# FNet, differential-attention, recurrent and mixture-of-experts layers over latent tokens

A Trainium2 kernel in raw Bass, and a series of changes to it. Each change is traced through the code, then its result is given.

The kernel builds one instruction list per engine; `op` records an instruction, with a semaphore increment and a returned `Tok` unless `inc=False`, and `wait` turns such tokens into waits on an engine's list. Weights stream through a ring of SBUF slots on the Sync queue, and most large products run as three float32r matmuls over high and low halves, those of the activations made by `pair_of` and `norm`. There are eight PSUM banks; `take_bank` hands out those in `avail` in rotation, skipping held ones, and `free[b]` holds the token of the last reader of a bank. Attention runs 16 jobs, 8 heads by 2 query tiles: `scores` fills a probability buffer, `turn` transposes it, and `values` multiplies by V, with `wq_ok`, `pb_ok` and `wt_ok` guarding reuse. Large tiles are taken with `own` and released with `give_back`, and lists from `everything()` order the first writes into reused memory.

## The inputs

The reference program's inputs, by name, type and shape:

~~~text
x: float32 [1, 256, 1024]
c: float32 [1, 1024]
ctx: float32 [1, 256, 1024]
c_ctx: float32 [1024]
w_ada: float32 [2, 1024, 6144]
b_ada: float32 [2, 6144]
norm_gain: float32 [2, 2, 1024]
ffn_w_in: float32 [2, 1024, 5632]
ffn_w_out: float32 [2, 2816, 1024]
fnet_w_out: float32 [1, 1024, 1024]
fnet_b_out: float32 [1, 1024]
diff_w_in: float32 [1, 1024, 3072]
diff_q_gain: float32 [1, 2, 64]
diff_k_gain: float32 [1, 2, 64]
diff_lambda: float32 [1, 4, 64]
diff_subln_gain: float32 [1, 128]
diff_w_out: float32 [1, 1024, 1024]
hgrn_w_in: float32 [0, 1024, 5120]
hgrn_lower_bound: float32 [2, 2, 1024]
hgrn_norm_gain: float32 [0, 128]
hgrn_w_out: float32 [0, 1024, 1024]
gqa_w_in: float32 [0, 1024, 1536]
gqa_q_gain: float32 [0, 128]
gqa_k_gain: float32 [0, 128]
gqa_w_out: float32 [0, 1024, 1024]
c_2: float32 [1, 1024]
w_ada_2: float32 [1, 1024, 6144]
b_ada_2: float32 [1, 6144]
g_mix_2: float32 [1, 1024]
g_ffn_2: float32 [1, 1024]
g_final_2: float32 [1024]
w_in_2: float32 [1, 1024, 2576]
conv_w_2: float32 [1, 4, 512]
conv_b_2: float32 [1, 512]
lru_wr_2: float32 [1, 8, 64, 64]
lru_br_2: float32 [1, 512]
lru_wi_2: float32 [1, 8, 64, 64]
lru_bi_2: float32 [1, 512]
lru_lambda_2: float32 [1, 512]
gla_wa2_2: float32 [1, 16, 256]
gla_ba_2: float32 [1, 256]
gla_gnorm_2: float32 [1, 128]
w_out_2: float32 [1, 1024, 1024]
w_coarse_2: float32 [1, 1024, 4]
b_coarse_2: float32 [1, 4]
w_fine_2: float32 [1, 1024, 32]
b_fine_2: float32 [1, 32]
w_gate_2: float32 [1, 32, 1024, 512]
w_up_2: float32 [1, 32, 1024, 512]
w_down_2: float32 [1, 32, 512, 1024]
~~~

## The kernel

This version passes the check below. Parts that the changes do not touch are left out, as marked.

~~~python
import math
from contextlib import ExitStack
import numpy as np
import concourse.bass as bass
from concourse import mybir
F32 = mybir.dt.float32
F32R = mybir.dt.float32r
I32 = mybir.dt.int32
U32 = mybir.dt.uint32
ALU = mybir.AluOpType
ACT = mybir.ActivationFunctionType
AX = mybir.AxisListType.X
P = 128
D = 1024
KC = 8
L = 256
L2 = 512
DFF = 2816
FC = DFF // P
NE = 32
EPS = 1e-6
LAM_INIT = 0.8 - 0.6 * math.exp(-0.3 * 1)
BW = 2048
RING = 4
RING2 = 8
SLOTS = 64
NBLK = 72 + 2 * (22 + 12) + 4 + 12 + 4 + 10 + 4 + 6 * NE
COLS = [("ada0", 48), ("ada1", 48), ("ada2", 48), ("ng", 32), ("fb", 8), ("gmix", 8), ("gffn", 8),
        ("gfin", 8), ("cw", 16), ("cb", 4), ("br", 4), ("bi", 4), ("lam", 4), ("gba", 2), ("gn", 1),
        ("qg", 1), ("kg", 1), ("sg", 1), ("cond0", 16), ("cond2", 8)]
CAT = {}
NCOL = 0
for _n, _k in COLS:
    CAT[_n] = (NCOL, NCOL + _k)
    NCOL += _k
CONS = [("ident", 128), ("cos", 512), ("sin", 512),
        ("perm", 128), ("bd64", 128), ("ones", 128), ("causal", 128), ("iota", 8), ("slot", 64), ("tri", 128), ("sel", 2)]
KAT = {}
NCON = 0
for _n, _k in CONS:
    KAT[_n] = (NCON, NCON + _k)
    NCON += _k
FOUR = [("cdsd", 256), ("cl", 512), ("nsl", 512)]
FAT = {"cdsd": (0, 256), "cl": (256, 768), "nsl": (768, 1280)}
ROWS = [("lamrow", 256), ("rbias", 36)]
WTAIL = [("wrt", KC * 36), ("wlr", KC * 16), ("wr", 512), ("wi", 512)]
SMALL = ROWS + WTAIL
SAT = {}
NSM = 0
# ... lines 50 to 53 left out
    def __init__(self, sem, val):
        self.sem = sem
        self.val = val
class Eng:
    def __init__(self, sem):
        self.sem = sem
        self.n = 0
        self.q = []
        self.seen = {}
    def wait(self, *toks):
        for t in toks:
            if t is None:
                continue
            if isinstance(t, (list, tuple)):
                self.wait(*t)
                continue
            if self.seen.get(t.sem.name, 0) >= t.val:
                continue
            self.seen[t.sem.name] = t.val
            self.q.append(lambda e, t=t: e.wait_ge(t.sem, t.val))
    def op(self, fn, deps, inc=True):
        self.wait(*deps)
        if not inc:
            self.q.append(lambda e: fn(e))
            return None
        self.n += 1
        self.q.append(lambda e: fn(e).then_inc(self.sem, 1))
        return Tok(self.sem, self.n)
    def now(self):
        return Tok(self.sem, self.n) if self.n else None
    def run(self, e):
        for f in self.q:
            f(e)
    def tt(self, out, a, b, op, *deps):
        return self.op(lambda e: e.tensor_tensor(out, a, b, op), deps)
    def ts(self, out, a, s1, op0, *deps):
        return self.op(lambda e: e.tensor_scalar(out, a, s1, None, op0), deps)
    def ts2(self, out, a, s1, op0, s2, op1, *deps):
        return self.op(lambda e: e.tensor_scalar(out, a, s1, s2, op0, op1), deps)
    def stt(self, out, a, s, op0, b, op1, *deps):
        return self.op(lambda e: e.scalar_tensor_tensor(out, a, s, b, op0, op1), deps)
    def cp(self, out, a, *deps):
        return self.op(lambda e: e.tensor_copy(out, a), deps)
    def memset(self, out, v, *deps):
        return self.op(lambda e: e.memset(out, v), deps)
    def red(self, out, a, op, *deps):
        return self.op(lambda e: e.tensor_reduce(out, a, AX, op), deps)
    def recip(self, out, a, *deps):
        return self.op(lambda e: e.reciprocal(out, a), deps)
    def act(self, out, a, f, *deps, bias=0.0, scale=1.0, acc=None):
        if acc is not None:
            return self.op(lambda e: e.activation(out, a, f, bias=bias, scale=scale, accum_out=acc), deps)
        return self.op(lambda e: e.activation(out, a, f, bias=bias, scale=scale), deps)
    def mm(self, out, lhsT, rhs, start, stop, *deps, inc=False, skip=False):
        return self.op(lambda e: e.matmul(out, lhsT, rhs, start=start, stop=stop, skip_group_check=skip),
                       deps, inc)
    def tr(self, out, a, ident, *deps, inc=False):
        return self.op(lambda e: e.transpose(out, a, ident), deps, inc)
def program(nc, wblk, cols_d, cons_d, small_d, wa2_d, xin_d, dft_d, out_d):
    ctx = ExitStack()
    with ctx:
        def sb(name, shape, dt=F32):
            return ctx.enter_context(nc.sbuf_tensor(name, shape, dt))
        def sem(name):
            return ctx.enter_context(nc.semaphore(name))
        T = Eng(sem("s_pe"))
        V = Eng(sem("s_dve"))
        A = Eng(sem("s_act"))
        G = Eng(sem("s_pool"))
        S = Eng(sem("s_sp"))
# ... lines 124 to 140 left out
        def own(name, shape, dt=F32):
            g = nc.sbuf_tensor(name, shape, dt)
            held_mem.append(g)
            return g.__enter__()
        def give_back(keep=0):
            while len(held_mem) > keep:
                held_mem.pop().__exit__(None, None, None)
# ... lines 148 to 150 left out
        U = own("U", [P, 4, KC, 256])
# ... lines 152 to 154 left out
        def flatten(v):
            return v.rearrange("p a b c -> p (a b c)") if len(v.shape) == 4 else v.rearrange("p a b -> p (a b)")
        def squares(v):
            return flatten(v)[:, 0:KC * L2].rearrange("p (k n) -> p k n", k=KC)
        bank = [ctx.enter_context(nc.psum_tensor(f"bank{i}", [P, 512], F32)) for i in range(8)]
# ... lines 160 to 162 left out
        held = set()
        def take_bank():
            while avail[rr[0] % len(avail)] in held:
                rr[0] += 1
            i = avail[rr[0] % len(avail)]
            rr[0] += 1
            return i
        def col(name, i=0, n=1):
            a = CAT[name][0] + i
            return cols[:, a:a + n]
        def con(name):
            return cons[:, KAT[name][0]:KAT[name][1]]
        def sml(name):
            return small[:, SAT[name][0]:SAT[name][1]]
        def part(mem, off, *shape):
            n = int(np.prod(shape))
            v = mem[:, off:off + n]
            if len(shape) == 2:
                return v.rearrange("p (a b) -> p a b", a=shape[0])
            if len(shape) == 3:
                return v.rearrange("p (a b c) -> p a b c", a=shape[0], b=shape[1])
            return v
        s_in = {}
        def load(name, dst, src):
            s_in[name] = Tok(sem("s_in_" + name), 16)
            A.q.append(lambda e: e.dma_start(dst, src).then_inc(s_in[name].sem, 16))
        load("cols", cols[:, :], cols_d)
        load("x", xT[:, :, :], xin_d)
# ... lines 191 to 202 left out
        def fetch(tag, used=BW):
            n = len(tags)
            tags.append(tag)
            if more:
                i = n - more["base"]
                slot = (more["base"] + i % RING2) % RING if i % RING2 < RING else i % RING2
                before = n - RING if i < RING else n - RING2
                S.wait(released[before] if not RING <= i < RING2 else more["free"])
            else:
                slot = n % RING
# ... lines 213 to 216 left out
            dst, src = ring_slots[slot][:, 0:used], wblk[n, :, 0:used]
            S.q.append(lambda e: e.dma_start(dst, src).then_inc(s_ring[slot], 16))
            return n
        def landed(n, used=BW):
            T.wait(place[n][1])
            return ring_slots[place[n][0]][:, 0:used]
        def weights(tag, used=BW):
            n = fetch(tag, used)
            return n, landed(n, used)
# ... lines 226 to 236 left out
        def split_begin():
            if plan and not going:
                tag, used = plan.pop(0)
                n = fetch(tag, used)
                going.append([tag, used, n, parts_n[0] % 2, 0, []])
                parts_n[0] += 1
# ... lines 243 to 267 left out
        def mm3(out, w, x, start, stop, *deps, inc=False, swap=False, skip=False):
            T.wait(*deps)
            for n, (i, j) in enumerate(((0, 0), (0, 1), (1, 0))):
                a, b = (x[i], w[j]) if swap else (w[i], x[j])
                t = T.mm(out, a, b, start and n == 0, stop and n == 2, inc=inc and n == 2, skip=skip)
            return t
        def release(n, tok):
            released[n] = tok
# ... lines 276 to 293 left out
        def ada_flush():
            while ada_turn:
                layer, cg, ta = ada_turn.pop(0)
                b = take_bank()
                for j in range(4):
                    t = T.mm(bank[b][:, 2 * j:2 * j + 2], arow[:, j * P:(j + 1) * P], con("sel"), True, True, ta, free[b],
                             s_in["cons"], inc=(j == 3))
                pv = bank[b][:, 0:8].rearrange("p (c s) -> p s c", s=2)
                for s in range(1 if layer == 2 else 2):
                    o = s * 48 + cg * 4
                    free[b] = V.tt(mod[:, layer, o:o + 4], pv[:, s, :], col(f"ada{layer}", cg * 4, 4), ALU.add, t,
                                   s_in["cols"])
                    mod_tok[(layer, s, cg // 2)] = free[b]
        def modcol(layer, s, part, c):
            o = s * 48 + part * 8 + c
            return mod[:, layer, o:o + 1]
        acount = [0]
        def gain_cols(layer, s, part, gname, goff):
            o = acount[0]
            acount[0] += 8
            m = mod[:, layer, s * 48 + part * 8:s * 48 + part * 8 + 8]
            t = V.stt(amod[:, o:o + 8], m, 1.0, ALU.add, col(gname, goff, 8), ALU.mult, mod_tok[(layer, s, part)])
            return amod[:, o:o + 8], t
        def per_chunk(t_src, c):
            return t_src[c] if isinstance(t_src, dict) else t_src
        def sumsq(src, n, t_src, inv, sq, sq_free):
            guard = [V.now(), T.now()]
            b = take_bank()
            for c in range(KC):
                if c % 2:
                    ts = V.tt(sq[:, c, 0:n], src[:, c, :], src[:, c, :], ALU.mult, per_chunk(t_src, c), sq_free)
                else:
                    ts = A.act(sq[:, c, 0:n], src[:, c, :], ACT.Square, per_chunk(t_src, c), sq_free)
                t = T.mm(bank[b][:, 0:n], ones, sq[:, c, 0:n], c == 0, c == KC - 1, free[b], ts, s_in["cons"],
                         inc=(c == KC - 1))
            return rsqrt_of(bank[b][:, 0:n], rst[:, 0, 0:n], inv, t, b, guard)
        def rsqrt_of(src, dst, inv, t, b, guard=None):
            t1 = A.act(dst, src, ACT.Sqrt, t, t_eps, guard, bias=eps, scale=inv)
            free[b] = t1
            return V.recip(dst, dst, t1)
        def norm(streams, n, t_src, sq, sq_free, dst, dst_free):
            tr = sumsq(xT[:, :, 0:n], n, t_src, 1.0 / D, sq, sq_free)
            done = {}
            for c in range(KC):
                done[c] = []
                for (a, b_), acols, bcol, tk in streams:
                    y = dst[:, c, a:b_] if bcol is None else sq[:, c, a:b_]
                    t = V.stt(y, xT[:, c, a:b_], acols[:, c:c + 1], ALU.mult, rst[:, 0, a:b_], ALU.mult, tr, tk,
                              dst_free if bcol is None else None)
                    if bcol is not None and isinstance(dst, tuple):
                        hi, lo = dst[0][:, c, a:b_], dst[1][:, c, a:b_]
                        t = A.act(hi, y, ACT.Identity, t, tk, dst_free, bias=bcol(c))
                        t = V.stt(lo, y, bcol(c), ALU.add, hi.bitcast(F32), ALU.subtract, t)
                    elif bcol is not None:
                        t = A.act(dst[:, c, a:b_], y, ACT.Identity, t, tk, dst_free, bias=bcol(c))
                    done[c].append(t)
            return done
        def pair_of(hi, lo, src, *deps):
            t = A.act(hi, src, ACT.Copy, *deps)
            return V.tt(lo, src, hi.bitcast(F32), ALU.subtract, t)
        def columns(tag, nblk, rhs, n, t_rhs, sink, first=0):
            for b in range(first, first + nblk):
                j, wh, wl, tw = parts((tag, b))
                ws = [w.rearrange("p (k c) -> p k c", k=KC) for w in (wh, wl)]
                i = None
                for m in range(2):
                    if n == L2 or m == 0:
                        i = take_bank()
                    o = 0 if n == L2 else m * n
                    for k in range(KC):
                        t = mm3(bank[i][:, o:o + n], [w[:, k, m * P:(m + 1) * P] for w in ws], [x[:, k, 0:n] for x in rhs],
                                k == 0, k == KC - 1, free[i], tw, per_chunk(t_rhs, k),
                                inc=(k == KC - 1 and (m == 1 or n == L2)))
                    if n == L2:
                        free[i] = sink(2 * b + m, bank[i][:, :], t)
                    elif m == 1:
                        free[i] = sink(b, bank[i][:, 0:2 * n].rearrange("p (m n) -> p m n", m=2), t)
                parts_free[j] = t
        def rows(tag, first, nblk, lhs, ntile, t_lhs, sink):
            for b in range(first, first + nblk):
                j, wh, wl, tw = parts((tag, b))
                ws = [w.rearrange("p (k c) -> p k c", k=KC) for w in (wh, wl)]
                for pr in range(ntile // 2):
                    i = take_bank()
                    for m in range(2):
                        tile = 2 * pr + m
                        for k in range(KC):
                            t = mm3(bank[i][:, m * 256:(m + 1) * 256], [w[:, k, :] for w in ws],
                                    [x[:, k, tile * P:(tile + 1) * P] for x in lhs], k == 0, k == KC - 1, free[i], tw,
                                    per_chunk(t_lhs, k), inc=(m == 1 and k == KC - 1), swap=True)
                    free[i] = sink(b - first, pr, bank[i][:, :].rearrange("p (m n) -> p m n", m=2), t)
                parts_free[j] = t
        def ffn(layer, n, H, t_h, hid, hsp, sil, t_mem, gate_cols, each):
# ... lines 387 to 414 left out
                def hid_pair(k):
                    hsp_tok.append(pair_of(hsp[:, k % nsp, 0, 0:n], hsp[:, k % nsp, 1, 0:n], hid[:, k, 0:n], hid_tok[k],
                                           hsp_free[k % nsp]))
# ... lines 418 to 444 left out
            return done
        def everything():
            return [x for x in (T.now(), V.now(), A.now(), G.now()) if x]
        def ffn_phase(layer, n, streams, t_src, gate_cols, each):
            t_mem = everything()
            give_back(2)
            H = (own(f"Hh{layer}", [P, KC, n], F32R), own(f"Hl{layer}", [P, KC, n], F32R))
# ... lines 452 to 457 left out
        def ada_step(k=1):
            for _ in range(k):
                if pending:
                    ada_group(*pending.pop(0))
# ... lines 462 to 474 left out
        cdsd = dft[:, 0:256]
        T.wait(s_in["dft"])
        for t4 in range(4):
            for g2 in range(4):
# ... lines 479 to 483 left out
                src = bank[i][:, :].rearrange("p (m n) -> p m n", m=2)
                dst = U[:, t4, 2 * g2:2 * g2 + 2, :]
                e = (t4 * 4 + g2) % 2
                tu[(t4, g2)] = free[i] = (A.act(dst, src, ACT.Copy, t, t_sq) if e else V.cp(dst, src, t, t_sq))
            ada_group(0, 6 + t4)
        cl = dft[:, 256:768].rearrange("p (t n) -> p t n", t=2)
        nsl = dft[:, 768:1280].rearrange("p (t n) -> p t n", t=2)
        ty = {}
        for g in range(KC):
            i = take_bank()
            for s in range(2):
                n4 = 0
                for t2 in range(2):
                    for r, f in ((0, cl), (1, nsl)):
                        t = T.mm(bank[i][:, s * L:(s + 1) * L], U[:, 2 * s + t2, g, r * P:(r + 1) * P], f[:, t2, :],
                                 n4 == 0, n4 == 3, free[i], tu[(2 * s + t2, g // 2)], inc=(s == 1 and n4 == 3))
                        n4 += 1
            free[i] = ty[g] = pair_of(yh[:, g, :], yl[:, g, :], bank[i][:, :], t)
            if g < 2:
                ada_group(0, 10 + g)
# ... lines 504 to 506 left out
        def fnet_sink(c, ps, t):
            a = A.act(tmp[:, c % 4, :], ps, ACT.Identity, t, tmp_ok.get(c - 4), bias=col("fb", c))
            tx[c] = []
            for s in range(2):
                tx[c].append(V.stt(xT[:, c, s * L:(s + 1) * L], tmp[:, c % 4, s * L:(s + 1) * L], modcol(0, s, 2, c), ALU.mult,
                                   xT[:, c, s * L:(s + 1) * L], ALU.add, a, mod_tok[(0, s, 2)]))
            tmp_ok[c] = tx[c]
            return a
        columns("fnet", 4, (yh, yl), L2, ty, fnet_sink)
        a0l, t0l = gain_cols(0, 0, 4, "ng", 8)
        a0c, t0c = gain_cols(0, 1, 4, "ng", 8)
        tx = ffn_phase(0, L2, [(lat, a0l, lambda c: modcol(0, 0, 3, c), t0l), (cx, a0c, lambda c: modcol(0, 1, 3, c), t0c)],
                       tx, lambda s, c: modcol(0, s, 5, c), lambda: ada_step(1))
        ada_step(24)
        ada_flush()
        a1l, t1l = gain_cols(1, 0, 1, "ng", 16)
        a1c, t1c = gain_cols(1, 1, 1, "ng", 16)
        t_ffn = everything()
        give_back(2)
        H = (own("Hh", [P, KC, L2], F32R), own("Hl", [P, KC, L2], F32R))
        att = own("att", [P, 14336])
        th = norm([(lat, a1l, lambda c: modcol(1, 0, 0, c), t1l), (cx, a1c, lambda c: modcol(1, 1, 0, c), t1c)],
                  L2, tx, part(att, 0, KC, L2), t_ffn, H, t_ffn)
        t_ffn = t_ffn + everything()
        lr = sml("lamrow").rearrange("p (a b) -> p a b", a=4)
        tl = V.tt(tiny[:, 0:64], lr[:, 0, :], lr[:, 1, :], ALU.mult, s_in["small"])
        tl2 = V.tt(tiny[:, 64:128], lr[:, 2, :], lr[:, 3, :], ALU.mult, s_in["small"])
        tl = V.red(lcol[:, 0:2], tiny[:, 0:128].rearrange("p (a b) -> p a b", a=2), ALU.add, tl, tl2)
        tl = A.act(lcol[:, 2:4], lcol[:, 0:2], ACT.Exp, tl)
        tl = V.tt(lcol[:, 4:5], lcol[:, 3:4], lcol[:, 2:3], ALU.subtract, tl)
        t_nlam = V.ts(lcol[:, 5:6], lcol[:, 4:5], -LAM_INIT, ALU.add, tl)
        nlam = lcol[:, 5:6]
        t_sg = V.ts(lcol[:, 6:7], col("sg"), 1.0 - LAM_INIT, ALU.mult, s_in["cols"])
        sgc = lcol[:, 6:7]
        qT = part(att, 0, KC, L)
        kT = part(att, 2048, KC, L2)
        vt = part(att, 6144, 4, D)
        WT = part(att, 10240, 2, 4, L)
        sq = part(att, 10240, 4, L2)
        pbuf = part(att, 12288, 2, 2, L2)
        oT = tmp.rearrange("p a (b n) -> p (a b) n", b=2)
        bd64 = con("bd64")
        perm = con("perm")
# ... lines 550 to 553 left out
        def head_norm(view, gname, t, n):
            j = pend_n[0] % 2
            pend_n[0] += 1
            tq = G.tt(sq[:, j, :].rearrange("p (m n) -> p m n", m=n), view, view, ALU.mult, t, sq_ok[j])
            b = take_bank()
            tm = T.mm(bank[b][:, :], bd64, sq[:, j, :], True, True, free[b], tq, inc=True)
            sq_ok[j] = tm
            r = rst[:, j, :]
            t2 = rsqrt_of(bank[b][:, :], r, 1.0 / 64, tm, b, rst_ok[j])
            t3 = V.stt(view, view, col(gname), ALU.mult, r.rearrange("p (m n) -> p m n", m=n), ALU.mult, t2, t)
            rst_ok[j] = t3
            return t3
        def rope(view, t):
            b = take_bank()
            pv = bank[b][:, :].rearrange("p (m n) -> p m n", m=2)
            tm = T.mm(pv, perm, view, True, True, free[b], t, inc=True)
            j = 2 + rope_n[0] % 2
            rope_n[0] += 1
# ... lines 572 to 583 left out
        def q_sink(b, ps, t):
            v = qT[:, 2 * b:2 * b + 2, :]
            ta = A.act(v, ps, ACT.Copy, t, t_ffn)
            later.append(("q", b, ta))
            flush(1)
            return ta
        def k_sink(c, ps, t):
            ta = A.act(kT[:, c, :], ps, ACT.Copy, t, t_ffn)
            later.append(("k", c, ta))
            flush(1)
            return ta
        def flush(keep):
            while len(later) > keep:
                what, i, ta = later.pop(0)
                if what == "q":
                    v = qT[:, 2 * i:2 * i + 2, :]
                    t = head_norm(v, "qg", ta, 2)
                    later2.append(("q", i, t))
                else:
                    v = kT[:, i, :].rearrange("p (m n) -> p m n", m=1)
                    t = head_norm(v, "kg", ta, 1)
                    k_ok[i] = t
                    if i % 2:
                        later2.append(("k", i, [t, k_ok[i - 1]]))
                while len(later2) > min(keep, 1):
                    rope_one()
        def rope_one():
            what, i, t = later2.pop(0)
            if what == "q":
                q_ok[2 * i] = q_ok[2 * i + 1] = rope(qT[:, 2 * i:2 * i + 2, :], t)
            else:
                t = rope(kT[:, i - 1:i + 1, 0:L], t)
                k_ok[i] = [k_ok[i], t]
                k_ok[i - 1] = [k_ok[i - 1], t]
        later2 = []
        columns("din", 4, H, L, th, q_sink)
        columns("din", 4, H, L2, th, lambda c, ps, t: k_sink(c - 8, ps, t), first=4)
        def v_sink(b, pr, ps, t):
            ta = A.act(vt[:, 2 * pr:2 * pr + 2, b * 256:(b + 1) * 256], ps, ACT.Copy, t, t_ffn)
            v_ok.append(ta)
            flush(0)
            return ta
        rows("din", 8, 4, H, 4, th, v_sink)
        flush(0)
        w_tok = {}
        pb_ok = [None, None]
        wt_ok = [None, None]
        wq_ok = [None, None]
        o_tok = []
        def scores(h, qt):
            res = []
            j = (2 * h + qt) % 2
            sc_ = tiny[:, 16 * j:16 * j + 16]
            for c in range(2):
                b = take_bank()
                pr = slice(64 * c, 64 * c + 64)
                tm = T.mm(bank[b][:, :], qT[pr, h, qt * P:(qt + 1) * P], kT[pr, h, :], True, True, free[b],
                          q_ok[h], k_ok[h], inc=True)
                t1 = V.red(sc_[:, c:c + 1], bank[b][:, :], ALU.max, tm, wq_ok[j])
                t1 = V.ts(sc_[:, 2 + c:3 + c], sc_[:, c:c + 1], -0.125, ALU.mult, t1)
                t2 = A.act(pbuf[:, j, c, :], bank[b][:, :], ACT.Exp, t1, pb_ok[j], bias=sc_[:, 2 + c:3 + c], scale=0.125,
                           acc=sc_[:, 4 + c:5 + c])
                free[b] = t2
                res.append(t2)
            t3 = V.recip(sc_[:, 6:8], sc_[:, 4:6], res)
            t4 = V.tt(sc_[:, 8:9], sc_[:, 7:8], nlam, ALU.mult, t3, t_nlam)
            t5 = V.ts(pbuf[:, j, 1, :], pbuf[:, j, 1, :], sc_[:, 8:9], ALU.mult, t4, res)
            t6 = V.stt(pbuf[:, j, 0, :], pbuf[:, j, 0, :], sc_[:, 6:7], ALU.mult, pbuf[:, j, 1, :], ALU.add, t5)
            wq_ok[j] = t6
            return t6
        def turn(h, qt, t6):
            j = (2 * h + qt) % 2
            b = take_bank()
            for k in range(4):
                tm = T.tr(bank[b][:, k * P:(k + 1) * P], pbuf[:, j, 0, k * P:(k + 1) * P], ident, free[b], t6, inc=(k == 3))
            pb_ok[j] = tm
            t7 = A.act(WT[:, h % 2, :, qt * P:(qt + 1) * P], bank[b][:, :].rearrange("p (k n) -> p k n", k=4), ACT.Copy,
                       tm, wt_ok[h % 2], hold)
            free[b] = t7
            w_tok[(h, qt)] = t7
        def values(h):
            b = take_bank()
            for k in range(4):
                tm = T.mm(bank[b][:, 0:L], vt[:, k, h * P:(h + 1) * P], WT[:, h % 2, k, :], k == 0, k == 3, free[b],
                          w_tok[(h, 0)], w_tok[(h, 1)], v_ok, inc=(k == 3))
            wt_ok[h % 2] = tm
            free[b] = A.act(oT[:, h, :], bank[b][:, 0:L], ACT.Copy, tm, t_ffn)
            o_tok.append(free[b])
        hold = everything()
        pb_ok = [hold, hold]
        wq_ok = [hold, hold]
        jobs = [(h, qt) for h in range(KC) for qt in range(2)]
        prev = None
        for h, qt in jobs:
            cur = (h, qt, scores(h, qt))
            if prev:
                turn(*prev)
                if prev[1] == 1:
                    values(prev[0])
            prev = cur
        turn(*prev)
        values(prev[0])
        od = {}
        so = part(att, 0, 4, L2)
        tq = G.tt(so.rearrange("p a (b n) -> p (a b) n", b=2), oT[:, :, :], oT[:, :, :], ALU.mult, o_tok, everything())
        t_att = everything()
        for pr in range(4):
            b = take_bank()
            tm = T.mm(bank[b][:, :], ones, so[:, pr, :], True, True, free[b], tq, inc=True)
            t2 = rsqrt_of(bank[b][:, :], rst[:, pr % 2, :], 1.0 / P, tm, b, [V.now(), G.now()])
            o2 = slice(2 * pr, 2 * pr + 2)
            t2 = V.stt(oT[:, o2, :], oT[:, o2, :], sgc, ALU.mult, rst[:, pr % 2, :].rearrange("p (m n) -> p m n", m=2),
                       ALU.mult, t2, t_sg)
            od[2 * pr] = od[2 * pr + 1] = pair_of(H[0][:, o2, 0:L], H[1][:, o2, 0:L], oT[:, o2, :], t2, t_att)
        tx = {}
        def add_sink(layer, chunk6):
            def f(b, ps, t):
                for m in range(2):
                    c = 2 * b + m
                    tx[c] = V.stt(xT[:, c, 0:L], ps[:, m, :], modcol(layer, 0, chunk6, c), ALU.mult, xT[:, c, 0:L],
                                  ALU.add, t, mod_tok[(layer, 0, chunk6)])
                return tx[c]
            return f
        columns("dout", 4, H, L, od, add_sink(1, 2))
        a1l, t1l = gain_cols(1, 0, 4, "ng", 24)
        tx = ffn_phase(1, L, [(lat, a1l, lambda c: modcol(1, 0, 3, c), t1l)], tx, lambda s, c: modcol(1, s, 5, c), lambda: None)
        a2, t2a = gain_cols(2, 0, 1, "gmix", 0)
        t_ffn = everything()
        give_back(2)
        H = (own("Hh2", [P, KC, L], F32R), own("Hl2", [P, KC, L], F32R))
        M = (own("Mh", [P, KC, L], F32R), own("Ml", [P, KC, L], F32R))
        wls = own("wls", [P, 2, KC * 16], F32R)
        mx = own("mx", [P, 14608])
        th = norm([(lat, a2, lambda c: modcol(2, 0, 0, c), t2a)], L, tx, part(mx, 0, KC, L2), t_ffn, H, t_ffn)
        t_ffn = t_ffn + everything()
        lx = part(mx, 0, 4, 260)
        ly = part(mx, 1040, 4, L)
        gq = part(mx, 2064, 2, L)
        gk = part(mx, 2576, 2, L)
        gv = part(mx, 3088, 2, 512)
# ... lines 724 to 735 left out
        def in_sink(b, ps, t):
            if b < 2:
                r = A.act(lx[:, 2 * b:2 * b + 2, 3:3 + L], ps, ACT.Copy, t, t_ffn)
            elif b < 4:
                r = A.act(ly[:, 2 * b - 4:2 * b - 2, :], ps, ACT.Gelu_apprx_tanh, t, t_ffn)
            elif b == 4:
# ... lines 742 to 749 left out
        def gv_sink(b, pr, ps, t):
            r = V.cp(gv[:, :, b * 256:(b + 1) * 256], ps, t, t_ffn)
            gv_tok.append(r)
            return r
# ... lines 754 to 762 left out
        def log1p_first(e, s, q, t):
            t = V.ts(s, e, 2.0, ALU.add, t)
            t = V.recip(s, s, t)
            t = V.tt(s, s, e, ALU.mult, t)
            return V.tt(q, s, s, ALU.mult, t)
        def log1p_last(out, s, q, t):
            t = V.ts(out, q, 2.0 / 13, ALU.mult, t)
            for d_ in (11, 9, 7, 5, 3):
                t = V.stt(out, out, 2.0 / d_, ALU.add, q, ALU.mult, t)
            return V.stt(out, out, 2.0, ALU.add, s, ALU.mult, t)
# ... lines 773 to 790 left out
        def gates_first():
            xs["q"] = log1p_first(ge, gs, gw_, xs["e"])
        def gates_log():
            t = log1p_last(gt, gs, gw_, xs["q"])
            t = V.stt(gt, gz, 0.0, ALU.min, gt, ALU.subtract, t)
            xs["log"] = V.ts(gt, gt, 1.0 / 16, ALU.mult, t)
        def gates_sum():
# ... lines 798 to 806 left out
            xs["e1"] = A.act(gs, gb, ACT.Exp, tb)
            xs["e2"] = A.act(gw_, gb, ACT.Exp, tb, scale=-1.0)
            xs["e4"] = A.act(dec, bl[:, :, 63], ACT.Exp, tb)
        def gates_qk():
            xs["ke"] = G.tt(ke, flat(gk), ge, ALU.mult, xs["e3"], got[5])
            xs["qd"] = V.tt(flat(gq), flat(gq), gs, ALU.mult, xs["e1"], got[4])
            xs["kd"] = V.tt(kd, flat(gk), gw_, ALU.mult, xs["e2"], got[5])
        def keys_turn():
            b = take_bank()
            for m in range(2):
                for t2 in range(2):
                    tm = T.tr(bank[b][:, (2 * m + t2) * P:(2 * m + t2 + 1) * P], ke[:, m * L + t2 * P:m * L + (t2 + 1) * P],
                              ident, free[b], xs["ke"], inc=(m == 1 and t2 == 1))
            free[b] = xs["ket"] = A.act(ket, bank[b][:, :], ACT.Copy, tm)
        def st(pr, m, n):
            return xT[pr, 2 * m + n // 2, L + (n % 2) * P:L + (n % 2 + 1) * P]
        st_tok = {}
        def states():
            for n in range(3):
                half = slice(64 * (n % 2), 64 * (n % 2) + 64)
                b = take_bank()
                for m in range(2):
                    o = (2 * m + n // 2) * P
                    tm = T.mm(bank[b][:, m * 256:(m + 1) * 256], ket[half, o:o + P], gv[half, n // 2, m * 256:(m + 1) * 256],
                              True, True, free[b], xs["ket"], gv_tok, inc=(m == 1))
                for m in range(2):
                    for hh in range(2):
                        pr = slice(64 * hh, 64 * hh + 64)
                        src = bank[b][pr, m * 256 + hh * P:m * 256 + (hh + 1) * P]
                        if n == 0:
                            r = V.cp(st(pr, m, 0), src, tm, t_ffn)
                        else:
                            r = V.stt(st(pr, m, n), st(pr, m, n - 1), dec[pr, m * 4 + n:m * 4 + n + 1], ALU.mult, src,
                                      ALU.add, tm, xs["e4"], st_tok[(n - 1, m, hh)])
                        st_tok[(n, m, hh)] = r
                free[b] = r
        sTb = [rst[:, 0, :], rst[:, 1, :]]
        tm0 = G.memset(rst[:, :, :], 0.0, t_ffn, *[th[k] for k in range(KC)])
        causal = con("causal").bitcast(U32)
        oh_tok = []
        sc_tok = {}
        def chunk_scores():
            for t2 in range(2):
                for h in range(4):
                    m, hh = h // 2, h % 2
                    pr = slice(64 * hh, 64 * hh + 64)
                    b = take_bank()
                    o = m * L + t2 * P
                    tm = T.mm(bank[b][:, 0:P], kd[pr, o:o + P], flat(gq)[pr, o:o + P], True, True, free[b], xs["kd"], xs["qd"],
                              inc=True)
                    dst, src = sTb[t2][:, h * P:(h + 1) * P], bank[b][:, 0:P]
                    free[b] = sc_tok[(h, t2)] = V.op(
                        lambda e, dst=dst, src=src: e.copy_predicated(dst, causal, src), (tm, tm0, s_in["cons"]))
        gm, g_sq = [], {}
        def heads(m):
            for hh in range(2):
                h = 2 * m + hh
                pr = slice(64 * hh, 64 * hh + 64)
                b = take_bank()
                for t2 in range(2):
                    T.mm(bank[b][:, t2 * P:(t2 + 1) * P], gv[:, t2, h * P:(h + 1) * P], sTb[t2][:, h * P:(h + 1) * P],
                         t2 == 0, False, free[b], sc_tok[(h, t2)], skip=True)
                for n in range(1, 4):
                    tm = T.mm(bank[b][:, n * 64:(n + 1) * 64], st(pr, m, n - 1),
                              flat(gq)[pr, m * L + n * 64:m * L + (n + 1) * 64], False, n == 3, st_tok[(n - 1, m, hh)],
                              skip=True, inc=(n == 3))
                free[b] = r = A.act(mix[:, 4 + h, :], bank[b][:, 0:L], ACT.Copy, tm, t_ffn)
                oh_tok.append(r)
            v2 = mix[:, 4 + 2 * m:6 + 2 * m, :]
            g_sq[m] = G.tt(sq[:, 1 + m, :].rearrange("p (a b) -> p a b", a=2), v2, v2, ALU.mult, oh_tok, xs["qd"], xs["kd"])
        def heads_norm(pr):
            v2 = mix[:, 4 + 2 * pr:6 + 2 * pr, :]
            b = take_bank()
            tm = T.mm(bank[b][:, :], ones, sq[:, 1 + pr, :], True, True, free[b], g_sq[pr], inc=True)
            r2 = sq[:, 3 + pr, :]
            t2_ = rsqrt_of(bank[b][:, :], r2, 1.0 / P, tm, b, xs["ke"])
            t3 = V.stt(v2, v2, col("gn"), ALU.mult, r2.rearrange("p (a b) -> p a b", a=2), ALU.mult, t2_)
            t3 = V.tt(v2, v2, gg[:, 2 * pr:2 * pr + 2, :], ALU.mult, t3, got[8 + pr])
            o2 = slice(4 + 2 * pr, 6 + 2 * pr)
            gm.append(pair_of(M[0][:, o2, :], M[1][:, o2, :], v2, t3, t_ffn))
        tcv = {}
        def conv(i):
            for c in (2 * i, 2 * i + 1):
                t = V.ts2(xc[:, c, :], lx[:, c, 0:L], col("cw", c), ALU.mult, col("cb", c), ALU.add, got[i], tz)
                for k in range(1, 4):
                    t = V.stt(xc[:, c, :], lx[:, c, k:k + L], col("cw", 4 * k + c), ALU.mult, xc[:, c, :], ALU.add, t)
                tcv[c] = t
        sp, se, s_, q_, o_ = (lcol[:, 24 + 4 * i:28 + 4 * i] for i in range(5))
        def decay_rate():
            lamc = col("lam", 0, 4)
            t = V.ts(sp, lamc, -1.0, ALU.mult)
            t2_ = V.tt(se, sp, lamc, ALU.min, t)
            t = A.act(se, se, ACT.Exp, t2_)
            t = log1p_last(o_, s_, q_, log1p_first(se, s_, q_, t))
            t = V.stt(o_, sp, 0.0, ALU.max, o_, ALU.add, t)
            xs["sp"] = V.ts(o_, o_, -8.0, ALU.mult, t)
        def lru_gates():
# ... lines 904 to 917 left out
        def lru_decay():
            for c in range(4):
                t = V.ts(la[:, c, :], lr_[:, c, :], o_[:, c:c + 1], ALU.mult, xs["wr"], xs["sp"], tcv[3], tcv[2], tcv[1], tcv[0])
            xs["th"] = A.act(fw0, fla, ACT.Tanh, t, t_ffn, scale=-1.0)
            xs["a2"] = A.act(fw1, fla, ACT.Exp, t, t_ffn, scale=2.0)
            xs["a"] = A.act(flr, fla, ACT.Exp, t)
            xs["gx"] = G.tt(fli, fli, fxc, ALU.mult, xs["wi"], tcv[3])
        def lru_input():
            t = V.stt(fw1, fw1, 1.0, ALU.add, fw0, ALU.mult, xs["th"], xs["a2"])
            t = V.ts(fw1, fw1, 1e-30, ALU.max, t)
            t = A.act(fw1, fw1, ACT.Sqrt, t)
            xs["u"] = V.tt(fw1, fw1, fli, ALU.mult, t, xs["gx"])
        mx_tok = {}
        def lru_scan():
            for c in range(4):
                a_, u_, o2 = lr_[:, c, :], w1[:, c, :], la[:, c, :]
                r = V.op(lambda e, a_=a_, u_=u_, o2=o2: e.tensor_tensor_scan(o2, a_, u_, 0.0, ALU.mult, ALU.add),
                         (xs["u"], xs["a"]))
                xs[("y", c)] = G.tt(mix[:, c, :], la[:, c, :], ly[:, c, :], ALU.mult, r, got[2], got[3], t_ffn)
        def lru_out():
            for c in range(4):
                mx_tok[c] = pair_of(M[0][:, c, :], M[1][:, c, :], mix[:, c, :], xs[("y", c)], t_ffn)
        def project(b):
            columns("win", 1, H, L, th, in_sink, first=b)
# ... lines 942 to 1019 left out
            def y(a, n=1, base=base):
                return tiny[:, base + a:base + a + n]
            lg = y(0, 36)
            t = V.tt(lg, bank[b][:, t2 * 64:t2 * 64 + 36], sml("rbias"), ALU.add, tm, t_prev)
            def first_max(vals, n, m, eq, ix, oh, t):
                t = V.red(m, vals, ALU.max, t)
                t = V.ts(eq, vals, m, ALU.is_equal, t)
                t = V.tt(eq, eq, iota[:, 0:n], ALU.mult, t)
                t = V.red(ix, eq, ALU.min, t)
                return V.ts(oh, iota[:, 0:n], ix, ALU.is_equal, t)
# ... lines 1030 to 1078 left out
        NP = NE // 2
# ... lines 1080 to 1088 left out
        def rel(tag):
            return released[blk[tag]]
        def last_of(tag, out, lhsT, rhs, start, stop, skip=False):
            T.q.append(lambda e: e.matmul(out, lhsT, rhs, start=start, stop=stop,
                                          skip_group_check=skip).then_inc(s_rel, 1))
            return rel(tag)
        T, V, A = Eng(sem("s_pe_r")), Eng(sem("s_dve_r")), Eng(sem("s_act_r"))
# ... lines 1096 to 1099 left out
        def small_bank():
            flip[0] ^= 1
            return 4 + flip[0]
        g_tok, gx_tok, gu_tok = {}, {}, {}
        def select(q):
            for t2 in range(2):
                for i in range(8):
                    e_ = 8 * q + i
                    g_tok[q] = V.ts(Gs[:, q % 2, t2, 64 * i:64 * i + 64], slot, rkm[:, t2, e_:e_ + 1], ALU.is_equal, t_rk,
                                    t_prev, gx_tok.get((q - 2, 7, "pe")))
# ... lines 1110 to 1173 left out
        def scatter(p):
            for c in range(KC):
                tm = T.mm(bank[acc[c // 2]][:, (c % 2) * L:(c % 2 + 1) * L], osb[:, p % 2, c * P:(c + 1) * P], Sw[:, p, :],
                          p == 0 and c % 2 == 0, p == NP - 1, acc_free[c // 2], o_tok2[(p, c // 4)], sw_tok[p],
                          skip=True, inc=(c == KC - 1))
            sc_done[p] = tm
# ... lines 1180 to 1200 left out
        T, V, A = Eng(sem("s_pe_d")), Eng(sem("s_dve_d")), Eng(sem("s_act_d"))
# ... lines 1202 to 1274 left out
        def after(x):
            r = Eng(x.sem)
            r.n = x.n
            return r
        T, V, A = (after(x) for x in mains)
# ... lines 1280 to 1303 left out
        def _(e):
            S.run(e)
        @block.scalar
        def _(e):
            branch(e, 2)
        @block.vector
        def _(e):
            branch(e, 1)
        @block.gpsimd
        def _(e):
            G.run(e)
        @block.tensor
        def _(e):
            branch(e, 0)
    return tags
def constants():
    f = np.zeros((P, NCON), np.float32)
    dft = np.zeros((P, 1280), np.float32)
    def put(name, a):
        m, at = (dft, FAT[name]) if name in FAT else (f, KAT[name])
        m[:, at[0]:at[1]] = np.asarray(a, np.float64).reshape(P, -1)
# ... lines 1325 to 1336 left out
    colp = np.tile(np.arange(64, dtype=np.float32), L // 64)
    a = np.concatenate([row[:, None] * inv, colp[:, None] * inv], 1).astype(np.float32)
    a = np.tile(a.astype(np.float64).T, (4, 1))
# ... lines 1340 to 1350 left out
    put("slot", np.tile(np.arange(64), (P, 1)))
    put("tri", np.triu(np.ones((P, P)), 1))
    put("iota", np.tile(np.arange(8) - 99.0, (P, 1)))
# ... lines 1354 to 1358 left out
def kernel(**inputs):
# ... lines 1360 to 1365 left out
    ap = {k: nc.dram_tensor("in_" + k, s, F32, kind="ExternalInput").ap() for k, s in shapes.items()}
    out = nc.dram_tensor("out_0", (P, KC, L), F32, kind="ExternalOutput").ap()
    tags = program(nc, ap["wblk"], ap["cols"], ap["cons"], ap["small"], ap["wa2"], ap["xin"], ap["dft"], out)
    def colblock(m, b):
        k = m.shape[0] // P
        return m[:, b * 256:(b + 1) * 256].reshape(k, P, 256).transpose(1, 0, 2).reshape(P, -1)
    def rowblock(m, r, n, h):
        return m[r * 512:r * 512 + n * P, h * 512:(h + 1) * 512].reshape(n, P, 512).transpose(1, 0, 2).reshape(P, -1)
# ... lines 1374 to 1394 left out
    def put(name, a):
        cols[:, CAT[name][0]:CAT[name][1]] = np.ascontiguousarray(a).reshape(-1, P).T
# ... lines 1397 to 1417 left out
    def puts(name, a):
        small[:, SAT[name][0]:SAT[name][1]] = a
    puts("lamrow", np.tile(w["diff_lambda"][0].reshape(1, -1), (P, 1)))
    puts("rbias", np.tile(np.concatenate([w["b_coarse_2"][0], w["b_fine_2"][0]])[None], (P, 1)))
# ... lines 1422 to 1438 left out
~~~

## The check

Each version is built for the chip and then run in the instruction-level simulator with its race detector on. The run must end, and the outputs must be finite and agree with the reference within bounds. A version can fail by a data race (a PSUM bank conflict among them), a semaphore race, a deadlock, NaN or inf, wrong values, a read of memory that it has not written, or a refusal by the build. The simulator fills memory that was never written with NaN and refuses most reads of bytes that still belong to an earlier tile.

## Change 1, to the kernel above

This one passes the check and is taken as given; a later change starts from it.

~~~diff
--- before.py
+++ after.py
@@ -626,9 +626,7 @@
         rows("din", 8, 4, H, 4, th, v_sink)
         flush(0)
         w_tok = {}
-        pb_ok = [None, None]
         wt_ok = [None, None]
-        wq_ok = [None, None]
         o_tok = []
         def scores(h, qt):
             res = []
~~~

## Change 2, to the kernel above

~~~diff
--- before.py
+++ after.py
@@ -847,16 +847,18 @@
         sc_tok = {}
         def chunk_scores():
             for t2 in range(2):
-                for h in range(4):
-                    m, hh = h // 2, h % 2
-                    pr = slice(64 * hh, 64 * hh + 64)
+                for m in range(2):
                     b = take_bank()
-                    o = m * L + t2 * P
-                    tm = T.mm(bank[b][:, 0:P], kd[pr, o:o + P], flat(gq)[pr, o:o + P], True, True, free[b], xs["kd"], xs["qd"],
-                              inc=True)
-                    dst, src = sTb[t2][:, h * P:(h + 1) * P], bank[b][:, 0:P]
-                    free[b] = sc_tok[(h, t2)] = V.op(
-                        lambda e, dst=dst, src=src: e.copy_predicated(dst, causal, src), (tm, tm0, s_in["cons"]))
+                    for hh in range(2):
+                        pr = slice(64 * hh, 64 * hh + 64)
+                        o = m * L + t2 * P
+                        tm = T.mm(bank[b][:, hh * P:(hh + 1) * P], kd[pr, o:o + P], flat(gq)[pr, o:o + P], True, True, free[b],
+                                  xs["kd"], xs["qd"], inc=(hh == 1))
+                    for hh in range(2):
+                        h = 2 * m + hh
+                        dst, src = sTb[t2][:, h * P:(h + 1) * P], bank[b][:, hh * P:(hh + 1) * P]
+                        free[b] = sc_tok[(h, t2)] = V.op(
+                            lambda e, dst=dst, src=src: e.copy_predicated(dst, causal, src), (tm, tm0, s_in["cons"]))
         gm, g_sq = [], {}
         def heads(m):
             for hh in range(2):
~~~

The change makes `chunk_scores` put the score products of two heads side by side in one bank, with one semaphore increment for both matmuls. Two things are to be checked: whether the matmuls that read partitions 0-63 and 64-127 of `kd` may write the same bank back to back, and whether the token `tm` and the last `free[b]` cover both heads' writes and reads.

For `hh` 0 the operands `kd[pr, o:o + P]` and `flat(gq)[pr, o:o + P]` start at partition 0, for `hh` 1 at partition 64, with 64 rows each, so the two matmuls use different row tiles of the array. Both outputs span 128 partitions of one bank, in columns 0 to 127 and 128 to 255. The first has `inc=False` and returns no token. The second lists the same `free[b]`, `xs["kd"]` and `xs["qd"]`, which `seen` already holds, so `wait` queues nothing between them.

The Trainium skill, "PSUM — Partial Sum Buffer", states that different row tiles must not access one bank at the same time, that software has to order them, and that four or more columns raise a collision error. Here 128 columns each can overlap in time.

The tokens themselves hold: matmuls complete in program order, so `tm` covers both heads, and the last `free[b]` belongs to the second copy on the in-order Vector queue. The unordered pair of writes comes first, inside the bank.

Verdict: it fails with a data race.

Result: the version failed with a data race.

~~~text
PsumBankConflict: PSUM bank conflict (core 0): PE WRITE(bank6) and the earlier PE WRITE(bank6) both use PSUM bank 6, partitions 0-31, and nothing orders them: the earlier instruction is PE instruction #5469 and engine PE is only synchronized with PE instructions through #5366. PSUM collision: two Tensor Engine matmuls from different row tiles (stationary operands at SBUF partitions 0 and 64, tiling mode 64x128) write the same PSUM bank quadrant (partitions 0-127 and 0-127) without ordering. The PE array runs different row tiles of one tiling mode concurrently; on trn2 this is NRT error 1004 (PSUM_COLLISION) at 4 or more fp32 columns per matmul and silently wrong sums at 1-2 columns. Order the two with a semaphore wait, or put them on different banks. (neuron-cc's scheduler fences such pairs, in a pass concourse does not run; Tile serializes the accesses to each PSUM bank.)
[cut]
~~~

## Change 3, on top of change 1

~~~diff
--- before.py
+++ after.py
@@ -333,10 +333,19 @@
             return V.recip(dst, dst, t1)
         def norm(streams, n, t_src, sq, sq_free, dst, dst_free):
             tr = sumsq(xT[:, :, 0:n], n, t_src, 1.0 / D, sq, sq_free)
-            done = {}
+            done = {c: [] for c in range(KC)}
+            pair = isinstance(dst, tuple)
+            def finish(c, ys):
+                for ((a, b_), acols, bcol, tk), y, t in ys:
+                    if bcol is not None and pair:
+                        hi, lo = dst[0][:, c, a:b_], dst[1][:, c, a:b_]
+                        t = V.stt(lo, y, bcol(c), ALU.add, hi.bitcast(F32), ALU.subtract, t)
+                    done[c].append(t)
+            prev = None
             for c in range(KC):
-                done[c] = []
-                for (a, b_), acols, bcol, tk in streams:
+                ys = []
+                for stream in streams:
+                    (a, b_), acols, bcol, tk = stream
                     y = dst[:, c, a:b_] if bcol is None else sq[:, c, a:b_]
                     t = V.stt(y, xT[:, c, a:b_], acols[:, c:c + 1], ALU.mult, rst[:, 0, a:b_], ALU.mult, tr, tk,
                               dst_free if bcol is None else None)
@@ -525,6 +534,7 @@
         give_back(2)
         H = (own("Hh", [P, KC, L2], F32R), own("Hl", [P, KC, L2], F32R))
         att = own("att", [P, 14336])
+        heads_sq = own("heads_sq", [P, L2])
         th = norm([(lat, a1l, lambda c: modcol(1, 0, 0, c), t1l), (cx, a1c, lambda c: modcol(1, 1, 0, c), t1c)],
                   L2, tx, part(att, 0, KC, L2), t_ffn, H, t_ffn)
         t_ffn = t_ffn + everything()
@@ -630,7 +640,7 @@
         o_tok = []
         def scores(h, qt):
             res = []
-            j = (2 * h + qt) % 2
+            j = (2 * h + qt) % 3
             sc_ = tiny[:, 16 * j:16 * j + 16]
             for c in range(2):
                 b = take_bank()
@@ -639,21 +649,22 @@
                           q_ok[h], k_ok[h], inc=True)
                 t1 = V.red(sc_[:, c:c + 1], bank[b][:, :], ALU.max, tm, wq_ok[j])
                 t1 = V.ts(sc_[:, 2 + c:3 + c], sc_[:, c:c + 1], -0.125, ALU.mult, t1)
-                t2 = A.act(pbuf[:, j, c, :], bank[b][:, :], ACT.Exp, t1, pb_ok[j], bias=sc_[:, 2 + c:3 + c], scale=0.125,
+                t2 = A.act(pbufs[j][:, c, :], bank[b][:, :], ACT.Exp, t1, pb_ok[j], bias=sc_[:, 2 + c:3 + c], scale=0.125,
                            acc=sc_[:, 4 + c:5 + c])
                 free[b] = t2
                 res.append(t2)
             t3 = V.recip(sc_[:, 6:8], sc_[:, 4:6], res)
             t4 = V.tt(sc_[:, 8:9], sc_[:, 7:8], nlam, ALU.mult, t3, t_nlam)
-            t5 = V.ts(pbuf[:, j, 1, :], pbuf[:, j, 1, :], sc_[:, 8:9], ALU.mult, t4, res)
-            t6 = V.stt(pbuf[:, j, 0, :], pbuf[:, j, 0, :], sc_[:, 6:7], ALU.mult, pbuf[:, j, 1, :], ALU.add, t5)
+            p0, p1 = pbufs[j][:, 0, :], pbufs[j][:, 1, :]
+            t5 = V.ts(p1, p1, sc_[:, 8:9], ALU.mult, t4, res)
+            t6 = V.stt(p0, p0, sc_[:, 6:7], ALU.mult, p1, ALU.add, t5)
             wq_ok[j] = t6
             return t6
         def turn(h, qt, t6):
-            j = (2 * h + qt) % 2
+            j = (2 * h + qt) % 3
             b = take_bank()
             for k in range(4):
-                tm = T.tr(bank[b][:, k * P:(k + 1) * P], pbuf[:, j, 0, k * P:(k + 1) * P], ident, free[b], t6, inc=(k == 3))
+                tm = T.tr(bank[b][:, k * P:(k + 1) * P], pbufs[j][:, 0, k * P:(k + 1) * P], ident, free[b], t6, inc=(k == 3))
             pb_ok[j] = tm
             t7 = A.act(WT[:, h % 2, :, qt * P:(qt + 1) * P], bank[b][:, :].rearrange("p (k n) -> p k n", k=4), ACT.Copy,
                        tm, wt_ok[h % 2], hold)
@@ -668,31 +679,43 @@
             free[b] = A.act(oT[:, h, :], bank[b][:, 0:L], ACT.Copy, tm, t_ffn)
             o_tok.append(free[b])
         hold = everything()
-        pb_ok = [hold, hold]
-        wq_ok = [hold, hold]
+        pb_ok = [hold] * 3
+        wq_ok = [hold] * 3
+        pbufs = [pbuf[:, 0, :, :], pbuf[:, 1, :, :], rst[:, :, :]]
         jobs = [(h, qt) for h in range(KC) for qt in range(2)]
-        prev = None
+        od, o_sq = {}, {}
+        o_free = [hold]
+        r = squ = heads_sq[:, :].rearrange("p (m n) -> p m n", m=2)
+        def square_heads(pr):
+            o2 = oT[:, 2 * pr:2 * pr + 2, :]
+            o_sq[pr] = G.tt(squ, o2, o2, ALU.mult, o_tok[2 * pr:2 * pr + 2], o_free[0])
+        def norm_heads(pr):
+            o2 = slice(2 * pr, 2 * pr + 2)
+            b = take_bank()
+            pv = bank[b][:, :].rearrange("p (m n) -> p m n", m=2)
+            tm = T.mm(pv, ones, squ, True, True, free[b], o_sq[pr], inc=True)
+            t2 = rsqrt_of(pv, r, 1.0 / P, tm, b, o_free[0])
+            t2 = V.stt(oT[:, o2, :], oT[:, o2, :], sgc, ALU.mult, r, ALU.mult, t2, t_sg)
+            o_free[0] = [tm, t2]
+            od[2 * pr] = od[2 * pr + 1] = pair_of(H[0][:, o2, 0:L], H[1][:, o2, 0:L], oT[:, o2, :], t2, hold)
+        late = []
+        def finish(job):
+            turn(*job)
+            if job[1] == 1:
+                values(job[0])
+                if late:
+                    norm_heads(late.pop(0))
+                if job[0] % 2:
+                    square_heads(job[0] // 2)
+                    late.append(job[0] // 2)
+        running = []
         for h, qt in jobs:
-            cur = (h, qt, scores(h, qt))
-            if prev:
-                turn(*prev)
-                if prev[1] == 1:
-                    values(prev[0])
-            prev = cur
-        turn(*prev)
-        values(prev[0])
-        od = {}
-        so = part(att, 0, 4, L2)
-        tq = G.tt(so.rearrange("p a (b n) -> p (a b) n", b=2), oT[:, :, :], oT[:, :, :], ALU.mult, o_tok, everything())
-        t_att = everything()
-        for pr in range(4):
-            b = take_bank()
-            tm = T.mm(bank[b][:, :], ones, so[:, pr, :], True, True, free[b], tq, inc=True)
-            t2 = rsqrt_of(bank[b][:, :], rst[:, pr % 2, :], 1.0 / P, tm, b, [V.now(), G.now()])
-            o2 = slice(2 * pr, 2 * pr + 2)
-            t2 = V.stt(oT[:, o2, :], oT[:, o2, :], sgc, ALU.mult, rst[:, pr % 2, :].rearrange("p (m n) -> p m n", m=2),
-                       ALU.mult, t2, t_sg)
-            od[2 * pr] = od[2 * pr + 1] = pair_of(H[0][:, o2, 0:L], H[1][:, o2, 0:L], oT[:, o2, :], t2, t_att)
+            running.append((h, qt, scores(h, qt)))
+            if len(running) > 2:
+                finish(running.pop(0))
+        for job in running:
+            finish(job)
+        norm_heads(late.pop(0))
         tx = {}
         def add_sink(layer, chunk6):
             def f(b, ps, t):
~~~

The change gives `scores` and `turn` a third buffer in `rst`, moves the per-head normalisation into the attention loop through `heads_sq`, and adds an uncalled helper to `norm`. Two things are to be checked: whether `tm`, `t2` and `o_free` order every reuse of `heads_sq` as square and as reciprocal root, and whether `rst` has no other user while it serves as `pbufs[2]`.

`heads_sq` is one tile of 512 columns, and `r` and `squ` name the same bytes. `finish` calls `square_heads` after heads 1, 3, 5 and 7, and `norm_heads` after heads 2, 4 and 6 and once behind the loop, so the two alternate four times. `G.tt` writes `squ`, `T.mm` reads it after `o_sq[pr]`, the Sqrt in `rsqrt_of` overwrites it after `tm`, and `V.recip` and `V.stt` follow on `t1` and `t2`. `o_free[0] = [tm, t2]` carries the last reader to the next `G.tt`. Every overwrite waits for the reads in front of it.

`head_norm` uses `rst` only before `hold = everything()`, and `pb_ok` and `wq_ok` start as `[hold] * 3`. Inside the loop `norm_heads` uses `r`, not `rst`. Job i = 2h + qt takes slot i % 3 in both `scores` and `turn`. `finish` of job i - 2 follows `scores` of job i, so `turn` of job i - 3 has already set the `pb_ok` that the Exp waits for. A later `sumsq` guards its Sqrt into `rst` with `V.now()` and `T.now()`.

Verdict: it passes the check.

Result: the version passed the check.

## Change 4, on top of change 3

~~~diff
--- before.py
+++ after.py
@@ -349,13 +349,13 @@
                     y = dst[:, c, a:b_] if bcol is None else sq[:, c, a:b_]
                     t = V.stt(y, xT[:, c, a:b_], acols[:, c:c + 1], ALU.mult, rst[:, 0, a:b_], ALU.mult, tr, tk,
                               dst_free if bcol is None else None)
-                    if bcol is not None and isinstance(dst, tuple):
-                        hi, lo = dst[0][:, c, a:b_], dst[1][:, c, a:b_]
-                        t = A.act(hi, y, ACT.Identity, t, tk, dst_free, bias=bcol(c))
-                        t = V.stt(lo, y, bcol(c), ALU.add, hi.bitcast(F32), ALU.subtract, t)
-                    elif bcol is not None:
-                        t = A.act(dst[:, c, a:b_], y, ACT.Identity, t, tk, dst_free, bias=bcol(c))
-                    done[c].append(t)
+                    if bcol is not None:
+                        t = A.act((dst[0] if pair else dst)[:, c, a:b_], y, ACT.Identity, t, tk, dst_free, bias=bcol(c))
+                    ys.append((stream, y, t))
+                if prev:
+                    finish(*prev)
+                prev = (c, ys)
+            finish(*prev)
             return done
         def pair_of(hi, lo, src, *deps):
             t = A.act(hi, src, ACT.Copy, *deps)
@@ -640,7 +640,7 @@
         o_tok = []
         def scores(h, qt):
             res = []
-            j = (2 * h + qt) % 3
+            j = (2 * h + qt) % 2
             sc_ = tiny[:, 16 * j:16 * j + 16]
             for c in range(2):
                 b = take_bank()
~~~

The change makes `norm` issue each chunk's `lo` subtraction one chunk late through `finish`, and makes `scores` index its buffers modulo 2. Two things are to be checked: whether every deferred subtraction still waits for its own `hi` and reaches `done[c]`, and whether `turn` transposes the buffer that `scores` filled for the same job, with `pb_ok` guarding that buffer's reuse.

`ys` keeps each stream with its `y` and the token of the activation that writes `hi`. `finish` waits for that token, subtracts, and appends to `done[c]`. Chunks 0 to 6 are finished one iteration later, and chunk 7 by the call behind the loop. `y` is `sq[:, c, a:b_]`, which chunk c + 1 leaves alone, so this place holds.

Number the jobs i = 2h + qt. `scores` fills `pbufs[i % 2]`, `turn` reads `pbufs[i % 3]`, and `finish` starts only when `running` holds three jobs. So `scores` of job 2 writes `pbufs[0]` before `turn` of job 0 is issued. Its Exp waits for `t1` and for `pb_ok[0]`, which is still `hold`; on the Tensor engine that reaches no further than job 2's own score matmul. The transposes of job 0 read `pbufs[0]` and wait for `free[b]` and job 0's `t6`. Neither side waits for the other, so the Exp can overwrite probabilities under the transposes.

`turn` of job 2 would also read `pbufs[2]`, which `scores` never fills, but that is two jobs later.

Verdict: it fails with a data race.

Result: the version failed with a data race.

~~~text
RaceCondition: Single-core race (core 0)
WRITE(att) without proper synchronization with prior op READ(att) which is PE instruction #3123, but this WRITE is only synchronized with PE instructions through #3121.
Prior Instruction I-10150 :  PE Matmult wait:S[s_dve]>=474 out=[dt.float32@bank2_set:[[512, 128], [1, 128]]] in=[dt.float32@cons_set:[[1866, 128], [1, 128]], dt.float32@att_set+12288:[[14336, 128], [1, 128]]] start_tensor_calc=True stop_tensor_calc=True is_transpose=True tile_size=(128, 128) tile_position=(0, 0) 
Current Instruction I-1879 : ACT Activation wait:S[s_dve]>=484 out=[dt.float32@att_set+12288:[[14336, 128], [1, 512]], dt.float32@tiny_set+4:[[256, 128], [1, 1]]] in=[dt.float32@bank0_set:[[512, 128], [1, 512]], dt.float32@tiny_set+2:[[256, 128], [1, 1]], 0.125, 0] func=ActivationFunctionType.Exp  update:S[s_act]++1
~~~

## Change 5, on top of change 3

~~~diff
--- before.py
+++ after.py
@@ -349,13 +349,13 @@
                     y = dst[:, c, a:b_] if bcol is None else sq[:, c, a:b_]
                     t = V.stt(y, xT[:, c, a:b_], acols[:, c:c + 1], ALU.mult, rst[:, 0, a:b_], ALU.mult, tr, tk,
                               dst_free if bcol is None else None)
-                    if bcol is not None and isinstance(dst, tuple):
-                        hi, lo = dst[0][:, c, a:b_], dst[1][:, c, a:b_]
-                        t = A.act(hi, y, ACT.Identity, t, tk, dst_free, bias=bcol(c))
-                        t = V.stt(lo, y, bcol(c), ALU.add, hi.bitcast(F32), ALU.subtract, t)
-                    elif bcol is not None:
-                        t = A.act(dst[:, c, a:b_], y, ACT.Identity, t, tk, dst_free, bias=bcol(c))
-                    done[c].append(t)
+                    if bcol is not None:
+                        t = A.act((dst[0] if pair else dst)[:, c, a:b_], y, ACT.Identity, t, tk, dst_free, bias=bcol(c))
+                    ys.append((stream, y, t))
+                if prev:
+                    finish(*prev)
+                prev = (c, ys)
+            finish(*prev)
             return done
         def pair_of(hi, lo, src, *deps):
             t = A.act(hi, src, ACT.Copy, *deps)
@@ -661,10 +661,10 @@
             wq_ok[j] = t6
             return t6
         def turn(h, qt, t6):
-            j = (2 * h + qt) % 3
+            j = (2 * h + qt) % 2
             b = take_bank()
             for k in range(4):
-                tm = T.tr(bank[b][:, k * P:(k + 1) * P], pbufs[j][:, 0, k * P:(k + 1) * P], ident, free[b], t6, inc=(k == 3))
+                tm = T.tr(bank[b][:, k * P:(k + 1) * P], pbuf[:, j, 0, k * P:(k + 1) * P], ident, free[b], t6, inc=(k == 3))
             pb_ok[j] = tm
             t7 = A.act(WT[:, h % 2, :, qt * P:(qt + 1) * P], bank[b][:, :].rearrange("p (k n) -> p k n", k=4), ACT.Copy,
                        tm, wt_ok[h % 2], hold)
~~~

The change defers the `lo` subtraction in `norm` by one chunk and makes `turn` index modulo 2 and read `pbuf` directly instead of `pbufs`. Two things are to be checked: whether every stream's `lo` is issued after its `hi` and recorded in `done[c]`, and whether `turn` reads, and marks free in `pb_ok`, the buffer that `scores` wrote for that job.

Each entry of `ys` carries the token of the `A.act` that wrote `hi`. `finish` hands it to the `V.stt` that writes `lo` and then appends to `done[c]`. Seven chunks are finished in the next iteration and the eighth behind the loop, so this place holds.

With i = 2h + qt, `scores` fills `pbufs[i % 3]`, where `pbufs[2]` is `rst`, while `turn` reads `pbuf[:, i % 2]`. Jobs 0 and 1 agree. Job 2's weights are in `rst`, but its `turn` transposes `pbuf[:, 0, 0]`, which lies in `pbufs[0]`, and job 3 owns that slot since 3 % 3 = 0.

The issue order is `scores` of 3, `turn` of 1, `values` of 0, `scores` of 4, `turn` of 2. Job 3's `t6` rewrites `p0` in place; its waits lead back to `turn` of job 0 through `pb_ok[0]` and to job 3's own score matmuls. The transposes of job 2 wait for `free[b]` and job 2's `t6`, not job 3's. Nothing orders that read against that write, and in either order job 2 gets another job's weights.

Verdict: it fails with a data race.

Result: the version failed with a data race.

~~~text
RaceCondition: Single-core race (core 0)
WRITE(att) without proper synchronization with prior op READ(att) which is PE instruction #3139, but this WRITE is only synchronized with PE instructions through #3128.
Prior Instruction I-10174 :  PE Matmult wait:S[s_dve]>=490 out=[dt.float32@bank2_set:[[512, 128], [1, 128]]] in=[dt.float32@cons_set:[[1866, 128], [1, 128]], dt.float32@att_set+12288:[[14336, 128], [1, 128]]] start_tensor_calc=True stop_tensor_calc=True is_transpose=True tile_size=(128, 128) tile_position=(0, 0) 
[cut]
~~~
